# A change to a kernel

A Trainium2 kernel in Tile. Each change is traced through the code before it is run; then its result is given, and at the end why.

## The inputs

From the reference program:

~~~python
D_MODEL = 1024
BATCH = 1
SEQ = 512
DEPTH = 1
DEC_BATCH = 8
DEC_SEQ = 1
PAST_LEN = 2048
PAGE_SIZE = 128
SSM_WIDTH = D_MODEL
SSM_GROUP = 16
SSM_GROUPS = SSM_WIDTH // SSM_GROUP
SSM_STATE = 64
SSM_CHUNK = 128
DT_MIN = 0.001
DT_MAX = 0.1
HEAD_DIM = 64
HEADS_PER_GROUP = 4
DIL_WINDOWS = (128, 512, 2048)
DIL_RATES = (1, 4, 16)
N_DIL_GROUPS = 3
ATTN_HEADS = N_DIL_GROUPS * HEADS_PER_GROUP
ATTN_WIDTH = ATTN_HEADS * HEAD_DIM
SLOT_WIDTH = HEADS_PER_GROUP * HEAD_DIM
Q_BLOCK = 128
ALIBI_MAX_EXP = 8.0
D_FF = 2816
RMS_EPS = 1e-6
IN_WIDTH = SSM_WIDTH + 3 * ATTN_WIDTH + 2 * D_MODEL
kernel_name = "hybrid_s5_dilated_attn_macaron_step"
F32 = jnp.float32
~~~

The reference program's inputs, by name, type and shape:

~~~text
x_prompt: float32 [1, 512, 1024]
x_sample: float32 [8, 1, 1024]
state_ssm_re: float32 [1, 8, 64, 64]
state_ssm_im: float32 [1, 8, 64, 64]
cache_kv_w128: float32 [1, 8, 128, 2, 4, 64]
cache_kv_w512: float32 [1, 8, 512, 2, 4, 64]
cache_kv_w2048: float32 [1, 8, 2048, 2, 4, 64]
ffn1_norm: float32 [1, 1024]
ffn1_w_gate: float32 [1, 1024, 2816]
ffn1_w_up: float32 [1, 1024, 2816]
ffn1_w_down: float32 [1, 2816, 1024]
mix_norm: float32 [1, 1024]
w_in: float32 [1, 1024, 5376]
ssm_lambda_re: float32 [1, 64, 64]
ssm_lambda_im: float32 [1, 64, 64]
ssm_b_re: float32 [1, 64, 64, 16]
ssm_b_im: float32 [1, 64, 64, 16]
ssm_c_re: float32 [1, 64, 16, 64]
ssm_c_im: float32 [1, 64, 16, 64]
ssm_d: float32 [1, 1024]
ssm_log_dt: float32 [1, 64]
w_glu: float32 [1, 1024, 1024]
q_gain: float32 [1, 64]
k_gain: float32 [1, 64]
w_proj_a: float32 [1, 1024, 1024]
w_proj_b: float32 [1, 256, 1024]
w_out: float32 [1, 1024, 1024]
ffn2_norm: float32 [1, 1024]
ffn2_w_gate: float32 [1, 1024, 2816]
ffn2_w_up: float32 [1, 1024, 2816]
ffn2_w_down: float32 [1, 2816, 1024]
~~~

## The kernel

This version passes the check below. Parts that the changes do not touch are left out, as marked.

~~~python
import math
from contextlib import ExitStack
import numpy as np
import concourse.bass as bass
import concourse.tile as tile
from concourse import mybir
from concourse.masks import make_identity
F32 = mybir.dt.float32
F32R = mybir.dt.float32r
I32 = mybir.dt.int32
AF = mybir.ActivationFunctionType
ALU = mybir.AluOpType
AX = mybir.AxisListType
PSUM = bass.MemoryType.PSUM
DRAM = bass.MemoryType.DRAM
D = 1024
DFF = 2816
NT = 520
H = 260
QW = 130
KB = 8
FB = 22
PARTS = ((0, 8), (8, 15), (15, 22))
NP = 32
CW = 144
NC = 136
LENS = (128, 512, 2048)
DILS = (1, 4, 16)
EPS = 1e-6
MAGIC = 12582912.0
WARM = 2
FIRST = (8, 0, 9, 1, 2, 10, 3, 11, 4, 5, 12, 6, 7)
K1 = 5
EARLY = 2
ENTER = 2
RB = 7
SC = 1.85
LV = (21, 22, 22, 24, 25, 25, 26, 26)
NB = (16, 17, 17, 17, 18, 18, 19, 20, 21, 22, 22, 22, 22)
AT = (23, 24, 26, 27, 27, 28, 28, 29, 29, 30, 30, 31, 31, 31, 32, 32, 33, 35, 37)
KS = (22, 23, 23, 24, 26, 26, 27, 28)
SM = (31, 31, 36, 39, 39)
YB = (29, 29, 29, 29, 29, 31, 31, 33)
NL = 12
KV = 8
GA = 3
WIN_ORDER = (8, 9, *range(8), *range(10, 42))
WR, WS, AHEAD = 2, 3, 3
def build(tc, A):
    nc = tc.nc
    V, S, G, T = nc.vector, nc.scalar, nc.gpsimd, nc.tensor
    dma = nc.sync.dma_start
    put = nc.scalar.dma_start
    later = nc.gpsimd.dma_start
    ctx = ExitStack()
    def pool(stack, name, bufs=1, space=None):
        kw = {} if space is None else {"space": space}
        return stack.enter_context(tc.tile_pool(name=name, bufs=bufs, **kw))
    cp = pool(ctx, "cp")
    wp = pool(ctx, "wp")
    xp = pool(ctx, "xp")
    tp = pool(ctx, "tp")
    dp = pool(ctx, "dp", space=DRAM)
    s1p = pool(ctx, "s1p", bufs=2, space=PSUM)
    uD = dp.tile([KB, 128, 4, CW], F32, name="uD")
    xD = dp.tile([KB, 128, NT], F32, name="xD")
    gD = dp.tile([16, 128, NT], F32, name="gD")
    pD = dp.tile([128, NP, 2, 64], F32, name="pD")
    qD = dp.tile([128, NP, 3, 64], F32, name="qD")
    kD = dp.tile([D, 112], F32, name="kD")
    yD = dp.tile([NP, 2, 16, 4, NC], F32, name="yD")
    qkD = dp.tile([8, 1536], F32, name="qkD")
    vD = dp.tile([8, 768], F32, name="vD")
    tD = dp.tile([2, 512, 8], F32, name="tD")
    rD = dp.tile([3, NT], F32, name="rD")
    hD = dp.tile([24, NT], F32, name="hD")
    wD = dp.tile([4, 1024], F32, name="wD")
    snD = dp.tile([8, 12], F32, name="snD")
    pnD = dp.tile([32, 3], F32, name="pnD")
    state = {"big": None}
    def col(name, shape, ap):
        t = cp.tile(shape, F32, name=name)
        dma(t, ap)
        return t
    def cache_moves():
        for g in (2, 1, 0):
            n = (LENS[g] - 1) * 512
            for b in range(8):
                src = A[f"kv{g}"][b].rearrange("w f -> (w f)")[512:]
                dst = A[f"okv{g}"][b].rearrange("w f -> (w f)")[0:n]
                rows = 512 if g == 2 else 128
                w = n // rows
                src = src.rearrange("(a w) -> a w", w=w)
                dst = dst.rearrange("(a w) -> a w", w=w)
                for a in range(0, rows, 128):
                    yield dst[a:a + 128], src[a:a + 128]
    copies = cache_moves()
    def behind(t):
        pace = tp.tile([1, 2], F32, name="pace", tag="pace", bufs=2)
        ins = G.tensor_copy(pace[0:1, 0:1], t[0:1, 0:1])
        return tc.issue_after(ins.ins)
    def move_rows(t):
        mv = next(copies, None)
        if mv is not None:
            with behind(t):
                later(mv[0], mv[1])
    def units():
        for wg, wu, wd in (("wg1", "wu1", "wd1"), ("wg2", "wu2", "wd2")):
            for m0, m1 in PARTS:
                for m in range(m0, m1):
                    yield A[wg][m]
                    yield A[wu][m]
                for m in range(KB):
                    yield A[wd][m, :, m0 * 128:m1 * 128]
            if wg == "wg1":
                for m in WIN_ORDER:
                    yield A["win"][m]
                for m in range(KB):
                    yield A["wglu"][m]
                for m in range(KB):
                    yield A["wpb"][m]
                    yield A["wpa"][m]
                for m in range(KB):
                    yield A["wout"][m]
    class Ring:
        def __init__(self, tiles):
            self.tiles, self.i = tiles, 0
        def next(self):
            t = self.tiles[self.i % len(self.tiles)]
            self.i += 1
            return t
    stream, ahead = units(), []
    raws = Ring([wp.tile([128, 1024], F32, name=f"wr{i}") for i in range(WR)])
    whs = Ring([wp.tile([128, 1024], F32R, name=f"wh{i}") for i in range(WS)])
    wls = Ring([wp.tile([128, 1024], F32R, name=f"wl{i}") for i in range(WS)])
    def wsplit(raw, h, l):
        S.activation(h, raw, AF.Copy)
        V.tensor_tensor(l, raw, h, ALU.subtract)
    def wfetch():
        ap = next(stream, None)
        if ap is None:
            return
        n = ap.shape[1]
        raw = raws.next()
        dma(raw[:, 0:n], ap)
        h, l = whs.next(), wls.next()
        wsplit(raw[:, 0:n], h[:, 0:n], l[:, 0:n])
        ahead.append([(h[:, c:c + 512], l[:, c:c + 512]) for c in range(0, n, 512)])
    def whalf(i, c):
        if c == 0:
            start.append((next(stream), raws.next(), whs.next(), wls.next()))
            ahead.append([])
        ap, *tiles_ = start[i]
        raw, h, l = (t[:, c:c + 512] for t in tiles_)
        dma(raw, ap[:, c:c + 512])
        wsplit(raw, h, l)
        ahead[i].append((h, l))
    start = []
    def wnext():
        while len(ahead) < AHEAD:
            n = len(ahead)
            wfetch()
            if len(ahead) == n:
                break
        return ahead.pop(0)
    def bigs(stack, name, n):
        p = pool(stack, name, space=PSUM)
        return Ring([p.tile([128, 2, 512], F32, name=f"{name}{i}") for i in range(n)])
    def big():
        return state["big"].next()
    def mark(i):
        tc.stamp_issue_order_token(i.ins, "products")
    def mm(ps, w, xs, k0=0, k1=None, cut=H, halves=(0, 1), between=None):
        n = len(xs)
        for k in range(k0, n if k1 is None else k1):
            xh, xl = xs[k]
            wh, wl = w[k // 4]
            c = slice(k % 4 * 128, (k % 4 + 1) * 128)
            for j, (a, b) in enumerate(((wh, xh), (wh, xl), (wl, xh))):
                for hf in halves:
                    x = b[:, cut:NT] if hf else b[:, 0:cut]
                    i = T.matmul(ps[:, hf, 0:x.shape[1]], lhsT=a[:, c], rhs=x,
                                 start=k == 0 and j == 0, stop=k == n - 1 and j == 2)
                    mark(i)
            if between is not None and k % 2:
                next(between, None)
    def two(t):
        return t.rearrange("p (a b) -> p a b", a=2)
    def pv(ps):
        return ps[:, :, 0:H]
    def tmp(tag, bufs=2):
        return tp.tile([128, NT], F32, name="t_" + tag, tag=tag, bufs=bufs)
    def rsqrt(y, v, t, q):
        V.tensor_scalar(t.bitcast(I32), v.bitcast(I32), 1, None, op0=ALU.logical_shift_right)
        V.tensor_scalar(y.bitcast(I32), t.bitcast(I32), -1.0, float(0x5F3759DF), op0=ALU.mult, op1=ALU.add)
        V.tensor_scalar(v, v, -0.5, None, op0=ALU.mult)
        for _ in range(3):
            V.tensor_tensor(q, y, y, ALU.mult)
            V.tensor_tensor(q, q, v, ALU.mult)
            V.scalar_tensor_tensor(y, q, 1.5, y, op0=ALU.add, op1=ALU.mult)
    class Norm:
        def __init__(self, wi):
            self.wi = wi
            self.xs = []
            self.sq = []
        def add(self, x, squares=True):
            m = len(self.xs)
            w = wn[:, self.wi * KB + m:self.wi * KB + m + 1]
            xh = xp.tile([128, NT], F32R, name="xh", tag="xh", bufs=KB)
            xl = xp.tile([128, NT], F32R, name="xl", tag="xl", bufs=KB)
            S.activation(xh, x, AF.Copy, scale=w)
            V.scalar_tensor_tensor(xl, x, w, xh, op0=ALU.mult, op1=ALU.subtract)
            self.xs.append((xh, xl))
            if squares:
                self.add_square(x)
        def add_square(self, x):
            if not self.sq:
                self.acc = tp.tile([128, NT], F32, name="acc", tag="acc", bufs=1)
                S.activation(self.acc, x, AF.Square)
            else:
                sq = tmp("sq")
                S.activation(sq, x, AF.Square)
                V.tensor_tensor(self.acc, self.acc, sq, ALU.add)
            self.sq.append(x)
        def finish(self, mark=lambda i: None, urgent=False):
            self.Q = tp.tile([128, QW], F32, name="Rq", tag="Rq", bufs=1)
            ps = s1p.tile([128, 512], F32, name="s1")
# ... lines 228 to 232 left out
            R = tp.tile([128, NT], F32, name="R", tag="R", bufs=1)
# ... lines 234 to 238 left out
            for hf in range(2):
                ps = s1p.tile([128, 512], F32, name="s1")
# ... lines 241 to 245 left out
    def split(pool_, th, tl, src, bufs, scale=None):
        h = pool_.tile([128, NT], F32R, name=th, tag=th, bufs=bufs)
        l = pool_.tile([128, NT], F32R, name=tl, tag=tl, bufs=bufs)
        if scale is None:
            S.activation(h, src, AF.Copy)
            V.tensor_tensor(l, src, h, ALU.subtract)
        else:
            S.activation(h, src, AF.Copy, scale=scale)
            V.scalar_tensor_tensor(l, src, scale, h, op0=ALU.mult, op1=ALU.subtract)
        return h, l
# ... lines 256 to 300 left out
    ones = cp.tile([128, 32], F32, name="ones")
    V.memset(ones, 1.0)
    ps = s1p.tile([128, 512], F32, name="s1")
# ... lines 304 to 306 left out
    X = [pf.tile([128, NT], F32, name="x", tag="x", bufs=KB) for m in range(KB)]
# ... lines 308 to 314 left out
    ident = cp.tile([128, 128], F32, name="ident")
# ... lines 316 to 330 left out
    def ssm_build():
        t32 = lambda name: sb.tile([128, NP], F32, name=name)
# ... lines 333 to 335 left out
        for g2 in range(2):
            src = A["log_dt"]
            dma(ldt[g2 * 64:(g2 + 1) * 64], bass.AP(tensor=src.tensor, offset=src.offset + g2 * NP, ap=[[0, 64], [1, NP]]))
        bre, bim, cre, cim = (sb.tile([128, NP, 16], F32, name=n) for n in ("bre", "bim", "cre", "cim"))
        for t, n in ((bre, "b_re"), (bim, "b_im"), (cre, "c_re"), (cim, "c_im")):
            dma(t, A[n].rearrange("p (a b) -> p a b", b=16))
        zer = sb.tile([16, 48], F32, name="zer")
        G.memset(zer, 0.0)
        later(kD.rearrange("(a c) f -> c a f", c=16)[:, :, 0:48], zer.unsqueeze(1).broadcast_to([16, 64, 48]))
        dsk = sb.tile([128, KB], F32, name="dsk")
        dma(dsk, A["dskip"])
        eye = sb.tile([128, 16], F32, name="eye")
# ... lines 348 to 350 left out
        def exp(out, x):
            V.tensor_scalar(a, x, -87.0, 88.0, op0=ALU.max, op1=ALU.min)
            V.tensor_scalar(b, a, 1.4426950408889634, MAGIC, op0=ALU.mult, op1=ALU.add)
            V.tensor_scalar(b, b, -MAGIC, None, op0=ALU.add)
            V.scalar_tensor_tensor(a, b, -0.693359375, a, op0=ALU.mult, op1=ALU.add)
            V.scalar_tensor_tensor(a, b, 2.12194440054690583e-4, a, op0=ALU.mult, op1=ALU.add)
            V.tensor_scalar(c, a, 1.0 / 5040, None, op0=ALU.mult)
            for n in (720, 120, 24, 6, 2, 1):
                V.scalar_tensor_tensor(c, c, 1.0 / n, a, op0=ALU.add, op1=ALU.mult)
            V.tensor_scalar(e.bitcast(I32), b, 8388608.0, 127 * 8388608.0, op0=ALU.mult, op1=ALU.add)
            V.scalar_tensor_tensor(out, c, 1.0, e, op0=ALU.add, op1=ALU.mult)
# ... lines 362 to 391 left out
        wq = [sb.tile([128, NP, 5], F32, name=n) for n in ("wqr", "wqi")]
        wr = [wq[0][:, :, t] for t in range(5)]
        wi = [wq[1][:, :, t] for t in range(5)]
        V.memset(wr[0], 1.0)
        V.memset(wi[0], 0.0)
        V.scalar_tensor_tensor(wr[1], e, 1.0, b, op0=ALU.add, op1=ALU.mult)
        V.tensor_tensor(wi[1], c, b, ALU.mult)
        V.tensor_scalar(a, wr[1], -1.0, None, op0=ALU.add)
        V.tensor_tensor(b, lr, lr, ALU.mult)
        V.tensor_tensor(c, lim, lim, ALU.mult)
        V.tensor_tensor(b, b, c, ALU.add)
        V.reciprocal(b, b)
        fr, fi = t32("fr"), t32("fi")
        V.tensor_tensor(c, a, lr, ALU.mult)
        V.tensor_tensor(e, wi[1], lim, ALU.mult)
        V.tensor_tensor(c, c, e, ALU.add)
        V.tensor_tensor(fr, c, b, ALU.mult)
        V.tensor_tensor(c, wi[1], lr, ALU.mult)
        V.tensor_tensor(e, a, lim, ALU.mult)
        V.tensor_tensor(c, c, e, ALU.subtract)
        V.tensor_tensor(fi, c, b, ALU.mult)
        yield
        def cmul(orr, oi, ar, ai, br, bi, t1, t2):
            V.tensor_tensor(t1, ar, br, ALU.mult)
            V.tensor_tensor(t2, ai, bi, ALU.mult)
            V.tensor_tensor(orr, t1, t2, ALU.subtract)
            V.tensor_tensor(t1, ar, bi, ALU.mult)
            V.tensor_tensor(t2, ai, br, ALU.mult)
            V.tensor_tensor(oi, t1, t2, ALU.add)
        cmul(wr[2], wi[2], wr[1], wi[1], wr[1], wi[1], a, b)
        cmul(wr[3], wi[3], wr[2], wi[2], wr[1], wi[1], a, b)
        cmul(wr[4], wi[4], wr[2], wi[2], wr[2], wi[2], a, b)
        xr, xi = wr[4], wi[4]
        for W in (W4, W32):
            V.tensor_copy(W[0][:, 0], xr)
            V.tensor_copy(W[0][:, 1], xr)
            V.tensor_scalar(W[1][:, 0], xi, -1.0, None, op0=ALU.mult)
            V.tensor_copy(W[1][:, 1], xi)
            if W is W4:
                for sq in (t32("w8r"), t32("w8i")), (t32("w16r"), t32("w16i")), (t32("w32r"), t32("w32i")):
                    cmul(*sq, xr, xi, xr, xi, a, b)
                    xr, xi = sq
        V.tensor_copy(A1[:, 0], wr[1])
        V.tensor_copy(A1[:, 1], wi[1])
        yield
        brr, bri = (sb.tile([128, NP, 16], F32, name=n) for n in ("brr", "bri"))
        t1 = sb.tile([128, 640], F32, name="st1")
        t2 = sb.tile([128, 640], F32, name="st2")
        v3 = lambda t: t[:, 0:512].rearrange("p (a b) -> p a b", b=16)
        bc = lambda t: t.unsqueeze(2).broadcast_to([128, NP, 16])
        cmul(brr, bri, bc(fr), bc(fi), bre, bim, v3(t1), v3(t2))
        yield
        pb = [sb.tile([128, 8, 4, 16], F32, name=n) for n in ("pbr", "pbi")]
        qb = [sb.tile([128, 8, 5, 16], F32, name=n) for n in ("qbr", "qbi")]
        bb2 = [sb.tile([128, 8, 2, 16], F32, name=n) for n in ("bpr", "bpi")]
        for t in bb2:
            G.memset(t, 0.0)
        for qt in range(4):
            pr = slice(qt * 8, qt * 8 + 8)
            t1v = t1[:, 0:512].rearrange("p (a s c) -> p a s c", s=4, c=16)
            t2v = t2[:, 0:512].rearrange("p (a s c) -> p a s c", s=4, c=16)
            def wrev(t):
                w = t[:, pr, 0:4]
                r = bass.AP(tensor=w.tensor, offset=w.offset + 3, ap=[list(w.ap[0]), list(w.ap[1]), [-1, 4], [0, 16]])
                return r
            bb = lambda t: t[:, pr].unsqueeze(2).broadcast_to([128, 8, 4, 16])
            for o, (x0, x1), op in ((pb[0], (brr, bri), ALU.subtract), (pb[1], (bri, brr), ALU.add)):
                V.tensor_tensor(t1v, wrev(wq[0]), bb(x0), ALU.mult)
                V.tensor_tensor(t2v, wrev(wq[1]), bb(x1), ALU.mult)
                V.tensor_tensor(o, t1v, t2v, op)
                yield
            for ri in range(2):
                ps = s1p.tile([128, 512], F32, name="s1")
                for j in range(4):
                    T.transpose(ps[:, j * 128:(j + 1) * 128], pb[ri][:, j * 2:j * 2 + 2].rearrange("p a s c -> p (a s c)"), ident)
                st = sb.tile([128, 512], F32, name="pst", bufs=2)
                S.activation(st, ps, AF.Copy)
                for a in range(2):
                    for g2 in range(2):
                        r = slice(g2 * 64, g2 * 64 + 64)
                        put(pD[r, qt * 8 + a:qt * 8 + 8:2, ri], st[a * 64:a * 64 + 64].rearrange("p (a b) -> p a b", b=128)[:, :, r])
                yield
            t1v = t1[:, 0:640].rearrange("p (a s c) -> p a s c", s=5, c=16)
            t2v = t2[:, 0:640].rearrange("p (a s c) -> p a s c", s=5, c=16)
            cb = lambda t: t[:, pr].unsqueeze(2).broadcast_to([128, 8, 5, 16])
            wb = lambda t: t[:, pr].unsqueeze(3).broadcast_to([128, 8, 5, 16])
            for o, (x0, x1), op in ((qb[0], (cre, cim), ALU.subtract), (qb[1], (cim, cre), ALU.add)):
                V.tensor_tensor(t1v, wb(wq[0]), cb(x0), ALU.mult)
                V.tensor_tensor(t2v, wb(wq[1]), cb(x1), ALU.mult)
                if op == ALU.add:
                    V.tensor_scalar(t1[:, 0:640], t1[:, 0:640], -1.0, None, op0=ALU.mult)
                    op = ALU.subtract
                V.tensor_tensor(o, t1v, t2v, op)
                yield
            for ri in range(2):
                dma(qD[:, pr, ri], qb[ri].rearrange("p a s c -> p a (s c)")[:, :, 16:80])
                for g2 in range(2):
                    r = slice(g2 * 64, g2 * 64 + 64)
                    S.activation(bb2[ri][r, :, g2], (brr, bri)[ri][r, pr], AF.Copy)
            for u in range(2):
                ps = s1p.tile([128, 512], F32, name="s1")
                for ri in range(2):
                    for j in range(4):
                        T.matmul(ps[j * 32:j * 32 + 32, 0:64], lhsT=bb2[ri][:, u * 4 + j].rearrange("p h c -> p (h c)"),
                                 rhs=qb[ri][:, u * 4 + j, 0:4].rearrange("p s c -> p (s c)"), start=ri == 0, stop=ri == 1)
                ks = sb.tile([128, 64], F32, name="ks", bufs=2)
                S.activation(ks, ps[:, 0:64], AF.Copy)
                m = qt * 2 + u
                V.scalar_tensor_tensor(ks[:, 0:16], eye, dsk[:, m:m + 1], ks[:, 0:16], op0=ALU.mult, op1=ALU.add)
                dma(kD[m * 128:(m + 1) * 128, 48:112], ks)
            yield
        kv_ = kD.rearrange("(a h c) f -> c a h f", h=2, c=16)
        for g2 in range(2):
            for s in range(4):
                r0 = g2 * 64 + s * 16
                later(qD[r0:r0 + 16, :, 2], kv_[:, :, g2, (3 - s) * 16:(3 - s) * 16 + 64])
        yield
    W4, W32 = ([cp.tile([128, 2, NP], F32, name=f"{n}{i}") for i in range(2)] for n in ("W4", "W32"))
    A1 = cp.tile([128, 2, NP], F32, name="A1")
    building = ssm_build()
    def fill1():
        next(building, None)
    hold = {}
    def last1(m, c, x):
        if m == 0:
            hold["n"] = Norm(1)
        x = X[m]
        dma(xD[m], x)
        hold["n"].add(x)
    ffn(pf, n1.xs, R1, X, last1, fill1, first)
    for _ in building:
        pass
    ffn1.close()
    mid = ExitStack()
    bigB = ExitStack()
    state["big"] = bigs(bigB, "bigB", 2)
    sps = ExitStack()
    sp = pool(sps, "sp", bufs=2, space=PSUM)
    qkp = pool(mid, "qkp")
    atp = pool(mid, "atp")
    n2 = hold["n"]
    R2 = n2.finish(urgent=True)
    sel = atp.tile([128, 46], F32, name="sel")
    dma(sel, A["sel"])
    ss = sp.tile([128, 512], F32, name="sb", tag="sb")
    qk = []
    def qk_block(b, between=None):
        ps = big()
        mm(ps, wnext(), n2.xs, between=between)
        t = qkp.tile([128, NT], F32, name="qk", tag="qk", bufs=12)
        S.activation(two(t), pv(ps), AF.Copy)
        qk.append(t)
        sq = tmp("sq")
        S.activation(sq, t, AF.Square)
        for q in range(4):
            T.matmul(ss[q * 32:q * 32 + 24, 0:QW], lhsT=sel[:, 22 - 2 * b:46 - 2 * b], rhs=sq[:, q * QW:(q + 1) * QW],
                     start=b == 0, stop=b == 11)
    qk_block(0)
    qk_block(1)
    ssm = ExitStack()
    smp = pool(ssm, "smp")
    NH = NP // 2
    XS = [smp.tile([128, 2, NH, 145], F32, name=f"XS{h}") for h in range(2)]
    x0 = tmp("G")[:, 0:NP * 16].rearrange("p (r x) -> p r x", r=2)
    for ri, n in enumerate(("x0_re", "x0_im")):
        dma(x0[:, ri], A[n])
    for h in range(2):
        S.activation(XS[h][:, :, :, 0:8], x0.rearrange("p r (a b) -> p r a b", b=8)[:, :, h * NH:(h + 1) * NH], AF.Copy)
        V.memset(XS[h][:, :, :, 8:9], 0.0)
    def uload(u):
        t = smp.tile([128, 4, CW], F32, name="ut", tag="ut", bufs=2)
        later(t, uD[u])
        return t
    mts = Ring([smp.tile([128, 12, 128], F32, name=f"mt{i}") for i in range(3)])
    for t in mts.tiles:
        G.memset(t[0:64, :, 64:128], 0.0)
        G.memset(t[64:128, :, 0:64], 0.0)
    def mload(ap, u, q):
        n = ap.shape[2]
        t = mts.next()
        for g2 in range(2):
            r = slice(g2 * 64, g2 * 64 + 64)
            q(t[r, 0:4 * n, r], ap[r, u * 4:u * 4 + 4].rearrange("p a n c -> p (a n) c"))
        return t
    def bank():
        return s1p.tile([128, 512], F32, name="s1")[:, 0:3 * NC].rearrange("p (a b) -> p a b", b=NC)
    def entry():
        for u in range(NP // 4):
            ut, mp = uload(u), mload(pD, u, dma)
            for a in range(4):
                p = u * 4 + a
                ps = bank()
                for ri in range(2):
                    mark(T.matmul(ps[:, ri], lhsT=mp[:, a * 2 + ri], rhs=ut[:, a, 8:CW], start=True, stop=True))
                S.activation(XS[p // NH][:, :, p % NH, 9:145], ps[:, 0:2], AF.Copy)
                yield
    entering = entry()
    def scan(h):
        X, pr = XS[h], slice(h * NH, (h + 1) * NH)
        sums = smp.tile([128, 2, NH, 16], F32, name="sums", tag="sums", bufs=2)
        def swap(x):
            return bass.AP(tensor=x.tensor, offset=x.offset + x.ap[1][0],
                           ap=[list(x.ap[0]), [-x.ap[1][0], 2]] + [list(d) for d in x.ap[2:]])
        def advance(out, W, x, add):
            n = 1 if len(x.shape) == 3 else x.shape[3]
            t1, t2 = (tmp(t)[:, 0:2 * NH * n] for t in "ST")
            w = [c[:, :, pr] for c in W]
            if n == 1:
                t1, t2 = (t.rearrange("p (r a) -> p r a", r=2) for t in (t1, t2))
            else:
                w = [c.unsqueeze(3).broadcast_to([128, 2, NH, n]) for c in w]
                t1, t2 = (t.rearrange("p (r a b) -> p r a b", r=2, b=n) for t in (t1, t2))
            V.tensor_tensor(t1, w[0], x, ALU.mult)
            V.tensor_tensor(t2, w[1], swap(x), ALU.mult)
            V.tensor_tensor(t1, t1, t2, ALU.add)
            V.tensor_tensor(out, add, t1, ALU.add)
        def at(j):
            return X[:, :, :, 8 + j:8 + j + 121:8]
        for j in range(1, 8):
            advance(sums, W4, sums if j > 1 else at(1), at(1 + j))
            yield
        for b in range(16):
            advance(X[:, :, :, 16 + 8 * b], W32, X[:, :, :, 8 + 8 * b], sums[:, :, :, b])
            if b % 2:
                yield
        for j in range(7):
            advance(at(j + 1), W4, at(j), at(j + 1))
            yield
        x0 = [X[:, ri, :, 0:8] for ri in range(2)]
        xn = [X[:, ri, :, 137:145] for ri in range(2)]
        t = tmp("S")[:, 0:8 * NH].rearrange("p (a b) -> p a b", b=8)
        ab = lambda ri: A1[:, ri, pr].unsqueeze(2).broadcast_to([128, NH, 8])
        for o, a, b, op in ((0, 0, 0, ALU.add), (0, 1, 1, ALU.subtract), (1, 0, 1, ALU.add), (1, 1, 0, ALU.add)):
            V.tensor_tensor(t, ab(a), x0[b], ALU.mult)
            V.tensor_tensor(xn[o], xn[o], t, op)
        o = tmp("G")[:, 0:18 * NH].rearrange("p (r a b) -> p r a b", r=2, b=9)
        S.activation(o, X[:, :, :, 136:145], AF.Copy)
        for ri in range(2):
            later(A["ostate"][ri][:, pr], o[:, ri])
        yield
    def scans():
        lo, hi = scan(0), scan(1)
        for order in ((lo,) * 7, (lo, hi) * 8, (lo, hi) * 7 + (hi,), (lo,), (hi,) * 8):
            for x in order:
                next(x, None)
                yield
    scanning = scans()
    paced = {"n": 0, "s": 0}
    side = []
    def pace(n=1):
        paced["n"] += n
        while paced["s"] < paced["n"] * SC:
            next(scanning, None)
            paced["s"] += 1
        for at, it in side:
            while at and at[0] <= paced["n"]:
                at.pop(0)
                next(it)
    def leave():
        for u in range(NP // 4):
            mt, ut, ps = mload(qD, u, later), uload(u), big()
            X, p0 = XS[u * 4 // NH], u * 4 % NH
            for a in range(4):
                p = p0 + a
                out = ps[:, a // 2, a % 2 * NC:(a % 2 + 1) * NC]
                mark(T.matmul(out, lhsT=mt[:, a * 3], rhs=X[:, 0, p, 0:NC], start=True, stop=False))
                mark(T.matmul(out, lhsT=mt[:, a * 3 + 1], rhs=X[:, 1, p, 0:NC], start=False, stop=False))
                mark(T.matmul(out, lhsT=mt[:, a * 3 + 2], rhs=ut[:, a, 0:NC], start=False, stop=True))
            S.activation(X[:, 0, p0:p0 + 4, 0:NC].rearrange("p (x a) b -> p x a b", x=2),
                         ps[:, :, 0:2 * NC].rearrange("p x (a b) -> p x a b", b=NC), AF.Copy)
            if u % 2 == 1:
                p = u * 4 - 4
                for g2 in range(2):
                    for t in range(4):
                        r0 = g2 * 64 + t * 16
                        dma(yD[p:p + 8, g2, :, t].rearrange("a k j -> k a j"), X[r0:r0 + 16, 0, p0 - 4:p0 + 4, 0:NC])
            yield
    leaving = leave()
    side.append((list(LV), leaving))
    us = Ring([atp.tile([128, 576], F32, name="us", tag="p", bufs=2).rearrange("p (s t) -> p s t", t=CW) for _ in range(2)])
    for t in us.tiles:
        G.memset(t, 0.0)
    for m in range(KB):
        ps = big()
        mm(ps, wnext(), n2.xs, between=entering if m > ENTER else None)
        u = us.next()
        for hf, c0, c1 in ((0, 0, 256), (0, 256, 260), (1, 260, 384), (1, 384, 512)):
            o = u[:, c0 // 128:(c1 + 127) // 128, 8 + c0 % 128:8 + (c1 - 1) % 128 + 1]
            src = ps[:, hf, c0 - hf * H:c1 - hf * H]
            r = R2[:, c0:c1]
            if c1 - c0 > 128:
                src, r = (x.rearrange("p (a b) -> p a b", b=128) for x in (src, r))
            else:
                o = o[:, 0]
            V.tensor_tensor(o, src, r, ALU.mult)
        for o in (u[:, 0, 0:8], u[:, 3, NC:CW]):
            V.tensor_tensor(o, ps[:, 1, 512 - H:520 - H], R2[:, 512:520], ALU.mult)
        for s in range(4):
            o = uD[m]
            dma(bass.AP(tensor=o.tensor, offset=o.offset + s * 16 * 4 * CW, ap=[[64 * 4 * CW, 2], [CW, 64], [1, CW]]), u[:, s])
        if m > 5:
            pace()
    Rt = atp.tile([128, 8], F32, name="Rt")
    def columns():
        for r in range(4):
            later(Rt[r * 32:r * 32 + 32, 0:4], rD[1, r * 128:r * 128 + 128].rearrange("(i a) -> a i", a=32))
        later(Rt[:, 4:8], rD[1, 0:512].rearrange("(r n) -> n r", r=4))
    for b in range(2, 12):
        qk_block(b, entering)
        if b == RB:
            with behind(qk[b]):
                columns()
        pace()
    nq = atp.tile([128, 576], F32, name="nq", tag="p", bufs=2)
    rv, rt, rq, rs = (nq[:, i * QW:(i + 1) * QW] for i in range(4))
    V.memset(rv, 1.0)
    for q in range(4):
        r = slice(q * 32, q * 32 + 24)
        V.scalar_tensor_tensor(rv[r], ss[r, 0:QW], 1.0 / 64, n2.Q[r], op0=ALU.mult, op1=ALU.mult)
    V.tensor_tensor(rv, rv, n2.Q, ALU.mult)
    V.tensor_scalar(rv, rv, EPS, None, op0=ALU.add)
    rsqrt(rs, rv, rt, rq)
    V.tensor_tensor(rs, rs, n2.Q, ALU.mult)
    for q in range(4):
        dma(hD[:, q * QW:(q + 1) * QW], rs[q * 32:q * 32 + 24])
    def tiles(t):
        return t.rearrange("p (i r a) -> p r i a", r=4, a=32)
    def mixed(t, r):
        return t.rearrange("p (r i a) -> p r i a", r=r, a=32)
    OB = atp.tile([128, 2, 2, 512], F32, name="OB")
    room = OB.rearrange("p a l t -> p (a l t)")
    hole = {"t": room[:, 0:NT]}
    norms = [room[:, (1 + i) * NT:(2 + i) * NT] for i in range(2)]
    last = [room[:, 3 * NT:3 * NT + 96], room[:, 3 * NT + 96:3 * NT + 144]]
    def spread(b):
        for x in range(2):
            dma(norms[b % 2][x * 64:x * 64 + 64], hD[2 * b + x:2 * b + x + 1].broadcast_to([64, NT]))
    def normalise(b):
        t, o, n, gain = qk[b], qk[b], norms[b % 2], gains[:, b // 6:b // 6 + 1]
        def scaled(x, y, z):
            V.scalar_tensor_tensor(x, y, gain, z, op0=ALU.mult, op1=ALU.mult)
        if b % 6 > 1:
            scaled(o[:, 0:512], n[:, 0:512], t[:, 0:512])
        else:
            o, hole["t"] = hole["t"], t
            qk[b] = o
            if b < 6:
                y, z = (x[:, 0:512].rearrange("p (r n) -> p r n", r=4) for x in (n, t))
                scaled(o[:, 0:512].rearrange("p (n r) -> p r n", r=4), y, z)
            else:
                for r in range(4):
                    scaled(tiles(o[:, 0:512])[:, r], *(mixed(x[:, 0:512], 4)[:, r] for x in (n, t)))
        scaled(last[0][:, b::12], n[:, 512:NT], t[:, 512:NT])
        if b < 10:
            spread(b + 2)
        if b >= 6:
            later(A["okT"][b - 6], qk[b][:, 0:512])
    def gate(i):
        ps = big()
        mm(ps, wnext(), n2.xs)
        t = tmp("sq")
        S.activation(two(t), pv(ps), AF.Copy)
        put(gD[i], t)
    def tokens(x):
        n = 96 - 48 * x
        pt = s1p.tile([128, 512], F32, name="s1")
        T.transpose(pt[0:n, 0:128], last[x], ident)
        o = atp.tile([128, 576], F32, name="tok", tag="p", bufs=2)[0:n, 0:128]
        S.activation(o, pt[0:n, 0:128], AF.Copy)
        later((qkD, vD)[x].rearrange("s (b f) -> (s b) f", f=128), o)
        for g in range(3):
            later(A[f"okv{g}"][:, LENS[g] - 1, x * 256:(x + 1) * 256], sampled[1 + x][:, g * 256:(g + 1) * 256])
    sampled = qkD[:, 0:768], qkD[:, 768:1536], vD
    def normal():
        for b in range(2):
            spread(b)
        for b in range(12):
            normalise(b)
            if b == 7:
                S.activation(hole["t"][:, 0:512], qk[0][:, 0:512], AF.Copy)
                qk[0] = hole["t"]
            yield
        tokens(0)
        yield
    side.append((list(NB), normal()))
    vt = atp.tile([128, 4, 768], F32, name="vt")
    for b in range(6):
        ps = big()
        mm(ps, wnext(), n2.xs, cut=256 if b < 2 else H)
        v = tmp("sq")
        if b < 2:
            for hf in range(2):
                S.activation(tiles(v[:, 0:512])[:, hf * 2:hf * 2 + 2], mixed(ps[:, hf, 0:256], 2), AF.Copy)
            S.activation(v[:, 512:520], ps[:, 1, 256:264], AF.Copy)
        else:
            S.activation(two(v), pv(ps), AF.Copy)
        pt = s1p.tile([128, 512], F32, name="s1")
        for r in range(4):
            T.transpose(pt[:, r * 128:(r + 1) * 128], v[:, r * 128:(r + 1) * 128], ident)
        for r in range(4):
            x = r if b < 2 else r + 4
            S.activation(vt[:, r, b * 128:(b + 1) * 128], pt[:, r * 128:(r + 1) * 128], AF.Copy, scale=Rt[:, x:x + 1])
        V.tensor_tensor(last[1][:, b::6], v[:, 512:520], R2[:, 512:520], ALU.mult)
        if b == 5:
            tokens(1)
        pace()
    later(A["ovt"].rearrange("r p f -> p r f"), vt)
    dist = atp.tile([128, 512], F32, name="dist")
    dma(dist, A["dist"])
    own, oth = (atp.tile([128, 2, 16, 2], F32, name=n) for n in ("own", "oth"))
    ob = []
    def attention(r):
        qc = slice(r * 128, (r + 1) * 128)
        lo = 0 if r else 128
        for hp in range(2):
            pair = [sp.tile([128, 512], F32, name="sb", tag="sb") for _ in range(2)]
            for g in range(3):
                for h2 in range(2):
                    pr = slice(h2 * 64, h2 * 64 + 64)
                    q, k = qk[g * 2 + hp], qk[6 + g * 2 + hp]
                    if g == 0:
                        o, kc = pair[h2][:, lo:256], slice(r * 128 - 128 + lo, r * 128 + 128)
                    else:
                        o, kc = pair[h2][:, 128 + g * 128:256 + g * 128], qc
                    T.matmul(o, lhsT=q[pr, qc], rhs=k[pr, kc], start=True, stop=True)
            pTs = []
            for h2 in range(2):
                h = hp * 2 + h2
                slope = -(2.0 ** (-8.0 * (h + 1) / 12))
                p = atp.tile([128, 576], F32, name="p", tag="p", bufs=2)[:, 0:512]
                V.scalar_tensor_tensor(p[:, lo:512], dist[:, lo:512], slope, pair[h2][:, lo:512], op0=ALU.mult, op1=ALU.add)
                st = own[:, :, r * 4 + h]
                if lo:
                    for l in range(2):
                        V.tensor_reduce(st[:, l, 0:1], p[:, (256 if l else lo):256 + l * 256], AX.X, ALU.max, negate=True)
                else:
                    V.tensor_reduce(st[:, :, 0], p.rearrange("p (l k) -> p l k", l=2), AX.X, ALU.max, negate=True)
                for l in range(2):
                    x = p[:, (256 if l else lo):256 + l * 256]
                    S.activation(x, x, AF.Exp, bias=st[:, l, 0:1], accum_out=st[:, l, 1:2])
                j0 = lo // 128
                pT = atp.tile([128, 4, 128], F32, name="pT", tag="pT", bufs=2)
                pt = s1p.tile([128, 512], F32, name="s1")
                for j in range(j0, 4):
                    T.transpose(pt[:, j * 128:(j + 1) * 128], p[:, j * 128:(j + 1) * 128], ident)
                S.activation(pT[:, j0:4], pt[:, lo:512].rearrange("p (a b) -> p a b", b=128), AF.Copy)
                pTs.append(pT)
                if h2:
                    po = s1p.tile([128, 512], F32, name="s1")
                    for j in range(j0, 4):
                        l, kt = j // 2, r if j > 1 else r - 1 + j
                        for x in range(2):
                            c = (j - 1 if l else 0) * 256 + (hp * 2 + x) * 64
                            T.matmul(po[x * 64:x * 64 + 64, l * 128:l * 128 + 128], lhsT=vt[:, kt, c:c + 64], rhs=pTs[x][:, j],
                                     start=j in (j0, 2), stop=j % 2 == 1)
                    S.activation(OB[:, hp, :, qc], po[:, 0:256].rearrange("p (l q) -> p l q", l=2), AF.Copy)
                yield
    def exchange():
        def nat(x):
            return x.rearrange("(r n) x -> n r x", r=4)
        def mix(x):
            return x.rearrange("(n r) x -> n r x", r=4)
        for l, v in ((0, nat), (1, mix)):
            later(v(tD[l]), own[:, l].rearrange("p (r h) x -> p r (h x)", r=4))
        for l, v in ((0, nat), (1, mix)):
            later(oth[:, l].rearrange("p (r h) x -> p r (h x)", r=4), v(tD[1 - l]))
    def combine():
        w = atp.tile([128, 3, 2, 16], F32, name="w")
        V.tensor_tensor(w[:, 0], own[:, :, :, 0], oth[:, :, :, 0], ALU.min)
        V.tensor_tensor(w[:, 1], w[:, 0], own[:, :, :, 0], ALU.subtract)
        V.tensor_tensor(w[:, 2], w[:, 0], oth[:, :, :, 0], ALU.subtract)
        S.activation(w[:, 1:3], w[:, 1:3], AF.Exp)
        V.tensor_tensor(w[:, 0], w[:, 1], own[:, :, :, 1], ALU.mult)
        V.tensor_tensor(w[:, 2], w[:, 2], oth[:, :, :, 1], ALU.mult)
        V.tensor_tensor(w[:, 0], w[:, 0], w[:, 2], ALU.add)
        V.reciprocal(w[:, 0], w[:, 0])
        x = w[:, 2].rearrange("p l r -> p (l r)")
        V.tensor_tensor(x.rearrange("p (h a) -> p a h", h=4), *(w[:, i].rearrange("p l (r h) -> p (l r) h", h=4) for i in (1, 0)), ALU.mult)
        pt = s1p.tile([128, 512], F32, name="s1")
        T.transpose(pt[0:32, 0:128], x, ident)
        wt = atp.tile([128, 576], F32, name="wt", tag="p", bufs=2)[0:32, 0:128]
        S.activation(wt, pt[0:32, 0:128], AF.Copy)
        later(wD.rearrange("h (a n) -> (h a) n", n=128), wt)
        W = vt.rearrange("p r f -> p (r f)")[:, 0:2048].rearrange("p (a f) -> p a f", a=2)
        for h in range(4):
            later(W[h % 2 * 64:h % 2 * 64 + 64, h // 2], wD[h:h + 1].broadcast_to([64, 1024]))
        yield
        for hp in range(2):
            t = atp.tile([128, 576], F32, name="ob", tag="p", bufs=2)[:, 0:NT]
# ... lines 881 to 886 left out
    def all_attention():
        for r in range(4):
            yield from attention(r)
        exchange()
        yield
        yield from combine()
    attending = all_attention()
    ys = []
    def y_block(m):
        y = tmp("G")
        src = yD[m * 4:m * 4 + 4].rearrange("a g k t j -> (a g k) t j")
        later(y[:, 0:512].rearrange("p (t j) -> p t j", t=4), src[:, :, 8:NC])
        later(y[:, 512:520], src[:, 0, 0:8])
        q = tmp("T")
        S.activation(q, y, AF.Square)
        V.tensor_scalar(q, q, 0.044715, 1.0, op0=ALU.mult, op1=ALU.add)
        V.tensor_tensor(q, q, y, ALU.mult)
        S.activation(q, q, AF.Tanh, scale=math.sqrt(2.0 / math.pi))
        V.scalar_tensor_tensor(y, q, 1.0, y, op0=ALU.add, op1=ALU.mult)
        ys.append(split(yp, "yh", "yl", y, KB, scale=0.5))
    spare = mts.tiles.pop().rearrange("p a b -> p (a b)")
    sc = atp.tile([128, 3, 8, 4], F32, name="sc")
    def heads(t):
        return t.rearrange("p (g h d) -> p g h d", g=3, h=4)
    def cached(t, b, kv):
        for g in range(3):
            n = LENS[g] // DILS[g]
            src = A[f"kv{g}"][b].rearrange("(n d) f -> n d f", d=DILS[g])[:, 0, kv * 256:(kv + 1) * 256]
            dma(t[:, g * 256:(g + 1) * 256], src)
    def scores():
        for b in range(8):
            kt, qb = spare[:, 0:768], spare[:, 768:1536]
            cached(kt, b, 0)
            dma(qb, sampled[0][b:b + 1].broadcast_to([128, 768]))
            V.tensor_tensor(qb, qb, kt, ALU.mult)
            V.tensor_reduce(sc[:, :, b, :], heads(qb), AX.X, ALU.add)
            yield
    def samples():
        pk = sap.tile([128, 3, 32], F32, name="pk")
        sbias = sap.tile([32, 384], F32, name="sbias")
        dma(sbias, A["sbias"])
        s8 = sap.tile([8, 12], F32, name="s8")
        q8, k8, v8 = (sap.tile([128, 768], F32, name="kvt", tag="kvt", bufs=KV)[0:8] for _ in range(3))
        for i, t in enumerate((q8, k8, v8)):
            later(t, sampled[i])
        L = sap.tile([32, 388], F32, name="L")
        st = sap.tile([32, 4], F32, name="sst")
        V.tensor_tensor(q8, q8, k8, ALU.mult)
        V.tensor_reduce(s8.rearrange("p (h g) -> p g h", g=3), heads(q8), AX.X, ALU.add)
        later(snD, s8)
        later(L[:, 384:387], snD.rearrange("b (h g) -> (b h) g", g=3))
        ahead_v = []
        def value():
            b = len(ahead_v)
            if b < 8:
                ahead_v.append(sap.tile([128, 768], F32, name="kvt", tag="kvt", bufs=KV))
                cached(ahead_v[b], b, 1)
# ... lines 944 to 946 left out
        pt = s1p.tile([128, 512], F32, name="s1")
# ... lines 948 to 953 left out
        V.tensor_scalar(L[:, 0:387], L[:, 0:387], st[:, 2:3], None, op0=ALU.mult)
        later(pnD, L[:, 384:387])
        pt = s1p.tile([128, 512], F32, name="s1")
        for g in range(3):
            T.transpose(pt[:, g * 32:(g + 1) * 32], L[:, g * 128:(g + 1) * 128], ident[0:32, 0:32])
        V.tensor_copy(pk, pt[:, 0:96].rearrange("p (a b) -> p a b", b=32))
        pn = sap.tile([8, 12], F32, name="pn")
        later(pn, pnD.rearrange("(b h) g -> b (h g)", h=4))
        yield
        V.tensor_tensor(heads(v8), heads(v8), pn.rearrange("p (h g) -> p g h", g=3).unsqueeze(3).broadcast_to([8, 3, 4, 64]), ALU.mult)
        o8 = sap.tile([8, 256], F32, name="o8")
        V.tensor_tensor(o8, v8[:, 0:256], v8[:, 256:512], ALU.add)
        V.tensor_tensor(o8, o8, v8[:, 512:768], ALU.add)
        oS = sap.tile([128, 768], F32, name="kvt", tag="kvt", bufs=KV)
        for x in range(2):
            po = sp.tile([128, 512], F32, name="sb", tag="sb")
# ... lines 970 to 977 left out
        own8 = sap.tile([128, 2, 8], F32, name="own8")
        pt = s1p.tile([128, 512], F32, name="s1")
# ... lines 980 to 982 left out
        pt = s1p.tile([128, 512], F32, name="s1")
# ... lines 984 to 991 left out
    def outputs():
        while len(ys) < KB:
            y_block(len(ys))
            yield
# ... lines 996 to 1029 left out
    def gated(m):
        g = []
        for i in (m, 8 + m):
            t = obp.tile([128, NT], F32, name="gt", tag="gt", bufs=2 * GA)
            dma(t, gD[i])
            V.tensor_tensor(t, t, R2, ALU.mult)
            S.activation(t, t, AF.Sigmoid)
            g.append(t)
        gates.append(g)
# ... lines 1039 to 1065 left out
    X = []
    for m in range(KB):
        x = pf.tile([128, NT], F32, name="x", tag="x", bufs=KB)
# ... lines 1069 to 1071 left out
    def last2(m, c, x):
        dma(two(A["oyT"][m])[:, c], x)
# ... lines 1074 to 1077 left out
def token_order():
    c = np.arange(512)
    return 4 * (c % 128) + c // 128
def tile_order():
    c = np.arange(128)
    return 4 * (c % 32) + c // 32
def u_order():
    return np.arange(D).reshape(KB, 4, 2, 16).transpose(0, 2, 3, 1).reshape(D)
# ... lines 1086 to 1107 left out
def wlay(w):
    k, m = w.shape
    return np.ascontiguousarray(w.reshape(k // 128, 128, m // 128, 128).transpose(2, 1, 0, 3)).reshape(m // 128, 128, k)
# ... lines 1111 to 1136 left out
OUTS = {
# ... lines 1138 to 1155 left out
def kernel(**inputs):
    import concourse.bacc as bacc
    from concourse.bass_utils import run_bass_kernel_spmd
    arrays = prep(inputs)
    nc = bacc.Bacc("TRN2", target_bir_lowering=False, num_devices=1)
    aps = {n: nc.dram_tensor("in_" + n, a.shape, mybir.dt.from_np(a.dtype), kind="ExternalInput").ap() for n, a in arrays.items()}
    for n, s in OUTS.items():
        aps[n] = nc.dram_tensor("out_" + n, s, F32, kind="ExternalOutput").ap()
    with tile.TileContext(nc, schedule_with_timeline_sim=True) as tc:
        build(tc, aps)
    r = run_bass_kernel_spmd(nc, [{"in_" + n: a for n, a in arrays.items()}], core_ids=[0])
    return post({n: r.results[0]["out_" + n] for n in OUTS})
~~~

## The check

Each version is built for the chip and then run in the instruction-level simulator with its race detector on. The run must end, and the outputs must be finite and agree with the reference within bounds. A version can fail by a data race, a semaphore race, a deadlock, NaN or inf, wrong values, a read of memory that it has not written, or a refusal by the build. The simulator fills memory that was never written with NaN and refuses most reads of bytes that still belong to an earlier tile. Tile gives a tile its slot at its first write; tiles of one tag take their slots in the order in which the code first writes them, while other ready work may be reordered; a deadlock over slots is found when the kernel is built.

## Change 1, to the kernel above

~~~diff
--- before.py
+++ after.py
@@ -32,7 +32,7 @@
 FIRST = (8, 0, 9, 1, 2, 10, 3, 11, 4, 5, 12, 6, 7)
 K1 = 5
 EARLY = 2
-ENTER = 2
+ENTER = 3
 RB = 7
 SC = 1.85
 LV = (21, 22, 22, 24, 25, 25, 26, 26)
@@ -577,7 +577,7 @@
         return s1p.tile([128, 512], F32, name="s1")[:, 0:3 * NC].rearrange("p (a b) -> p a b", b=NC)
     def entry():
         for u in range(NP // 4):
-            ut, mp = uload(u), mload(pD, u, dma)
+            ut, mp = uload(u), mload(pD, u, put)
             for a in range(4):
                 p = u * 4 + a
                 ps = bank()
@@ -688,7 +688,7 @@
             V.tensor_tensor(o, ps[:, 1, 512 - H:520 - H], R2[:, 512:520], ALU.mult)
         for s in range(4):
             o = uD[m]
-            dma(bass.AP(tensor=o.tensor, offset=o.offset + s * 16 * 4 * CW, ap=[[64 * 4 * CW, 2], [CW, 64], [1, CW]]), u[:, s])
+            later(bass.AP(tensor=o.tensor, offset=o.offset + s * 16 * 4 * CW, ap=[[64 * 4 * CW, 2], [CW, 64], [1, CW]]), u[:, s])
         if m > 5:
             pace()
     Rt = atp.tile([128, 8], F32, name="Rt")
~~~

### Trace

1. The diff, in order.
 - `ENTER = 2` becomes `ENTER = 3`. It is read in `between=entering if m > ENTER else None`, so it sets which u-block passes drive `entry()`. That generator writes `XS`, uses `s1p` banks, tag `ut` and ring `mts`.
 - `mload(pD, u, dma)` becomes `mload(pD, u, put)`: the `pD` loads into `mts` tiles move from the SP queue to the Activation queue.
 - The four stores of `u[:, s]` into `uD[m]` move from the SP queue to the GpSimd queue. Shapes are unchanged.

2. The store to `uD`. Can `uload(u)` read `uD[u]` before the store lands? Both are now issued from GpSimd, and the Trainium skill's DMA page says that two DMAs through one queue are not ordered without a completion wait. Here `uD` is a tile of pool `dp`, and the hand-built access pattern keeps `o.tensor`, so Tile records write then read and emits the wait. It is a plain fp32 SBUF-to-DRAM copy, which is legal from GpSimd. In code order, block m = 4 now first calls `entry()`, which loads `uD[0]`, stored after m = 0. Block m = 7 loads `uD[3]`. The store always comes first, with more margin than before.

3. The load of `pD` through `put`. It has the same source and destination, no cast and no accumulate, so it is legal from the Activation queue. `pD` was itself written with `put` in `ssm_build`; the tile dependency orders the load behind those writes. The `mts` tile's reuse after three loads is tracked the same way. The Activation instructions that follow it may start later, but the load depends on `pD` and the ring's earlier readers, which precede it.

4. Count the steps of `entry()`. `n2.xs` has KB = 8 pairs, and `if between is not None and k % 2: next(between, None)` fires at k = 1, 3, 5, 7, so there are four steps per product. Each step does one pair p: matmuls, then `S.activation(XS[p // NH][:, :, p % NH, 9:145], ...)`, then a yield. NP = 32 pairs, NH = 16.
 - Before: m = 3, 4, 5, 6 give 16 steps by the end of m = 6, so p = 0..15, all of `XS[0]`.
 - After: m = 4, 5, 6 give 12 steps, so p = 0..11 only.

5. Who consumes `XS[0]`, and when? `if m > 5: pace()` is unchanged. At m = 6, `paced["n"]` becomes 1 and `while paced["s"] < paced["n"] * SC` with SC = 1.85 runs for s = 0 and 1: two scan steps. Both come from `(lo,) * 7`, so both are `scan(0)`.

6. Does the first scan step touch the missing pairs? It runs `advance(sums, W4, at(1), at(2))`, where `at(j)` is `X[:, :, :, 8 + j:8 + j + 121:8]`. The third axis is whole: all 16 pairs. So it reads columns 9, 17, ..., 129 and 10, 18, ..., 130 of pairs 12..15. What has written `XS[0]` there? The setup writes columns 0:8 and the `memset` column 8:9. Columns 9:145 come only from `entry()`, which has reached p = 11. Nothing has written those bytes for pairs 12..15 under this name.

7. Could scheduling rescue it? The reads are traced in m = 6's `pace()`, and the writes of pairs 12..15 in m = 7's `mm`. Tile derives dependencies from trace order, so it makes the late writes wait for the early reads (write after read). The read therefore precedes the write on every schedule.

8. Does the other half suffer too? `scan(1)` starts at the ninth scan step. After n = 4, eight steps have run; at n = 5, after `qk_block(4)`, the loop continues to ten. Before the change the entry steps by then numbered 5·4 + 3·4 = 32, all pairs. After it they are 4·4 + 12 = 28, so pairs 28..31 of `XS[1]` are missing as well. The old counts fit exactly in both halves.

9. The end of the generator: 16 + 40 = 56 calls are available for 32 pairs, so all of `XS` is eventually filled. `leave()` starts at pace 21, far later. That does not undo the early reads, whose sums feed the scan and `ostate`.

10. Weighing. The two queue moves are ordered by tile dependencies. The `ENTER` change makes `scan(0)` read `XS[0]` pairs 12..15 ahead of their only writer, certain on every schedule. It is not a race, because the order is fixed. The bytes are either never written, hence NaN, or left from tiles of the closed pools, which the simulator refuses. The forecast is a read of memory not yet written, with NaN as the nearest alternative form.

Verdict before the run: it reads memory that it has not written, or goes out of bounds (chance of passing: 3 in 100).

### Result

The version read memory that it had not written, or went out of bounds.

~~~text
RuntimeError: Attempt to read data for sbuf tensor XS0_4642 (id: 283) accessed memory that's potentially conflicting with
  - bri_1331 (line 437, 
~~~

## Trying a fix

Steps 4 to 6 found this fault. `XS0_4642` is `XS[0]`, read early by `scan(0)`. `bri_1331`, listed at line 437, is a tile of `ssm_build` whose bytes `XS[0]` now covers. The message is cut there. Step 8's shortage in `XS[1]` also needs mending.

~~~diff
--- before.py
+++ after.py
@@ -690,5 +690,5 @@
             o = uD[m]
             later(bass.AP(tensor=o.tensor, offset=o.offset + s * 16 * 4 * CW, ap=[[64 * 4 * CW, 2], [CW, 64], [1, CW]]), u[:, s])
-        if m > 5:
+        if m > 6:
             pace()
     Rt = atp.tile([128, 8], F32, name="Rt")
@@ -702,5 +702,5 @@
             with behind(qk[b]):
                 columns()
-        pace()
+        pace(2 if b == 5 else 1)
     nq = atp.tile([128, 576], F32, name="nq", tag="p", bufs=2)
     rv, rt, rq, rs = (nq[:, i * QW:(i + 1) * QW] for i in range(4))
~~~

The first scan step now follows m = 7, when 16 entry steps have filled `XS[0]`. At b = 4 the count is 4: eight steps, all `scan(0)`. `scan(1)` starts after b = 5, with 32 pairs written. There `pace(2)` brings the count to 6, as before, so the later thresholds in `side` keep their places. Both queue moves stay. What remains is the risk of a second fault in those moves, hidden by the first, which looks small. Chance of passing: 91 in 100.

The patched version passed the check.

The run confirms the recounted pacing: no early read of `XS` remains, and both queue moves pass with it, though the patched version was not run on a chip. The patch cures the fault and keeps `ENTER = 3`. Each of the first ten scan steps now comes one product later, and four of the steps run together after b = 5. The `pace(2 if b == 5 else 1)` hunk was not tested alone. Four extra calls of `entering` before the `pace()` at m = 6 would restore both counts too (not run).

## Why change 1 failed

Tile orders accesses to the same bytes as traced, so a read traced before its only writer sees whatever the bytes held. Before the change, the four `entry()` calls of product m = 3 protected the first scan step. A chip would be harmed too: the sums feed the scan and `ostate`, and would be built from leftover bytes (not run).

The trace in hindsight. Steps 4 to 6 decided it, and step 7 rightly made the order fixed on every schedule.

The result settles step 10's choice between never-written and leftover bytes: they were leftover, and the printed part of the message names `bri`. Step 8's second fault was not reached in the failing run. The patch mends it as counted above. Steps 2 and 3 agree with the passing run, which keeps both queue moves. That `n2.xs` has eight pairs, as step 4 counts, rests partly on the left-out `ffn`, which calls `last1`. The pool `sb` of `bri` is also opened in left-out lines.

To carry over. When a change delays a generator that fills a tile in pieces, count its calls up to each consumer, and compare them with the pieces that the consumer reads. When the consumer is then delayed, recount the readers placed after it.
